# A change to a kernel

A Trainium2 kernel in raw Bass. Each change is traced through the code before it is run; then its result is given, and at the end why.

## The inputs

From the reference program:

~~~python
D_MODEL = 1024
BATCH = 1
SEQ = 128
DEPTH = 2
DEC_BATCH = 1
DEC_SEQ = 512
PAST_LEN = 128
GRID_W = 64
N_MIXERS = 2
N_MLA = (DEPTH + 1) // 2
N_CONV = DEPTH // 2
N_HEADS = 8
Q_LORA = 512
KV_LORA = 256
QK_NOPE = 128
QK_ROPE = 64
QK_DIM = QK_NOPE + QK_ROPE
V_DIM = 128
ROPE_THETA = 10000.0
CONV_WIDTH = 31
CONV_PAD = (CONV_WIDTH - 1) // 2
D_FF = ((8 * D_MODEL // 3 + 255) // 256) * 256
Q_BLOCK = 128
EPS = 1e-6
kernel_name = "hybrid_mla_conformer_diffusion_step"
_drawn_inputs = setup_inputs
def setup_inputs(seed: int = 0) -> dict:
    key = jax.random.key(seed)
    ks = iter(jax.random.split(key, 64))
    f32 = jnp.float32
    def w(shape, fan_in, mult=1.0):
        return jax.random.normal(next(ks), shape, f32) * (mult * fan_in ** -0.5)
    def gain(shape):
        return 1.0 + 0.02 * jax.random.normal(next(ks), shape, f32)
    def bias(shape):
        return 0.01 * jax.random.normal(next(ks), shape, f32)
    D = D_MODEL
    return {
        "x_prompt": jax.random.normal(next(ks), (BATCH, SEQ, D), f32),
        "x_sample": jax.random.normal(next(ks), (DEC_BATCH, DEC_SEQ, D), f32),
        "cache_ckv": jax.random.normal(next(ks), (DEC_BATCH, N_MLA, PAST_LEN, KV_LORA), f32),
        "cache_kpe": jax.random.normal(next(ks), (DEC_BATCH, N_MLA, PAST_LEN, QK_ROPE), f32),
        "c": jax.random.normal(next(ks), (DEC_BATCH, D), f32),
        "c_ctx": jax.random.normal(next(ks), (D,), f32),
        "w_mod": w((DEPTH, D, 6 * D), D, 0.5),
        "b_mod": bias((DEPTH, 6 * D)),
        "norm_mix": gain((DEPTH, D)),
        "norm_ffn": gain((DEPTH, D)),
        "mla_w_dq": w((N_MLA, D, Q_LORA), D),
        "mla_q_norm": gain((N_MLA, Q_LORA)),
        "mla_w_uq": w((N_MLA, Q_LORA, N_HEADS * QK_DIM), Q_LORA),
        "mla_w_dkv": w((N_MLA, D, KV_LORA + QK_ROPE), D),
        "mla_kv_norm": gain((N_MLA, KV_LORA)),
        "mla_w_ukv": w((N_MLA, KV_LORA, N_HEADS * (QK_NOPE + V_DIM)), KV_LORA),
        "mla_q_hnorm": gain((N_MLA, QK_DIM)),
        "mla_k_hnorm": gain((N_MLA, QK_DIM)),
        "mla_w_o": w((N_MLA, N_HEADS * V_DIM, D), N_HEADS * V_DIM),
        "conv_w_pw1": w((N_CONV, D, 2 * D), D),
        "conv_b_pw1": bias((N_CONV, 2 * D)),
        "conv_w_dw": w((N_CONV, CONV_WIDTH, D), CONV_WIDTH),
        "conv_b_dw": bias((N_CONV, D)),
        "conv_ln_g": gain((N_CONV, D)),
        "conv_ln_b": bias((N_CONV, D)),
        "conv_w_pw2": w((N_CONV, D, D), D),
        "conv_b_pw2": bias((N_CONV, D)),
        "ffn_w_gate": w((DEPTH, D, D_FF), D),
        "ffn_w_up": w((DEPTH, D, D_FF), D),
        "ffn_w_down": w((DEPTH, D_FF, D), D_FF),
    }
def setup_inputs(seed=0):
    import zlib
    import numpy as np
    out = dict(_drawn_inputs(seed))
    spreads = {}
    factors = {'cache_ckv': 6.065,
     'cache_kpe': 8.0,
     'b_mod': 4.171,
     'norm_mix': 2.968,
     'norm_ffn': 6.611,
     'mla_q_norm': 8.0,
     'mla_kv_norm': 2.949,
     'mla_q_hnorm': 8.0,
     'mla_k_hnorm': 8.0,
     'conv_b_pw1': 64.0,
     'conv_b_dw': 52.423,
     'conv_ln_g': 64.0,
     'conv_ln_b': 64.0,
     'conv_b_pw2': 64.0}
    for name, (base, spread) in spreads.items():
        noise = np.random.default_rng([zlib.crc32(name.encode()), seed]).standard_normal(out[name].shape)
        drawn = base * np.exp(spread * noise) if base else spread * noise
        out[name] = __import__('jax').numpy.asarray(drawn.astype(out[name].dtype))
    for name, factor in factors.items():
        out[name] = (out[name] * factor).astype(out[name].dtype)
    return out
~~~

## The kernel

This version passes the check below. Parts that the changes do not touch are left out, as marked.

~~~python
from contextlib import ExitStack
import numpy as np
import concourse.bass as bass
from concourse import mybir
P = 128
F32 = mybir.dt.float32
F32R = mybir.dt.float32r
I32 = mybir.dt.int32
ALU = mybir.AluOpType
ACT = mybir.ActivationFunctionType
CTX, LAT = 128, 512
TOK = CTX + LAT
PAST = 128
KEYS = CTX + PAST + LAT
D = 1024
KT = D // P
HALF = TOK // 2
HEADS, NOPE, ROPE, VD = 8, 128, 64, 128
QK = NOPE + ROPE
QL, KVL = 512, 256
QLT, KVT = QL // P, KVL // P
FF = 2816
FT = FF // P
TAPS, PAD = 31, 15
GRID_W = 64
THETA = 10000.0
EPS = 1e-6
# ... lines 28 to 31 left out
CHALF = (RUN + 1) // 2
DIAG_SLOTS = 15
QT = TOK // P
NKT = KEYS // P
DOWN_K = (8, 8, 6)
HW = TOK + 4
# ... lines 38 to 40 left out
HID_SLOTS = 10
UNIT = 2048
# ... lines 43 to 45 left out
V1 = {"b_mod": 0, "norm_mix": 96, "norm_ffn": 112}
# ... lines 47 to 51 left out
def rope_tables():
# ... lines 53 to 59 left out
    rot = np.zeros((P, P), np.float32)
    q = ROPE // 4
    for b in range(0, P, ROPE // 2):
        for i in range(q):
            rot[b + q + i, b + i] = -1.0
            rot[b + i, b + q + i] = 1.0
    return (np.concatenate([cos, cos]).astype(np.float32), np.concatenate([sin, sin]).astype(np.float32), rot)
COLG = 32
# ... lines 68 to 74 stand in the diff
MIDWAY = 4
FIRST_BG = 5
N_HALF = 2 * (12 - FIRST_BG)
BG_SLOTS = 6
BGW_ROUND = N_HALF * KT % BG_SLOTS
HOLD = 12
# ... lines 81 to 85 left out
def bg_sums(l, step):
    if l or step < 2:
        return (None, None)
    return {2: (0, 1), 3: (None, 2), 4: (None, 3)}.get(step, (step - 1, None))
# ... lines 90 to 98 stand in the diff
    o += [("qn", 0), ("rb", "ck"), ("pe", 0), "kpstat", ("kn", 0), "kprot", "ctxout", ("rot", 0), ("vt", 0)]
    o += [("hsum", 0), ("hst", 0), ("v", 0), ("rk", 0)]
    for h in range(HEADS):
        more = h + 1 < HEADS
# ... lines 103 to 119 left out
        for step, (kind, a, _) in enumerate(ffn_steps()):
# ... lines 121 to 144 left out
def program(nc, x_prompt, x_sample, cache_ckv, cache_kpe, c, c_ctx, w_mod, b_mod, norm_mix, norm_ffn,
# ... lines 146 to 150 left out
    const = {n: nc.inline_tensor(a, name=f"const_{n}").ap() for n, a in consts.items()}
    ctx = ExitStack()
    with ctx:
        base = (nc.sbuf_base + 63) // 64 * 64
        top = [base]
        def region(nbytes):
            at = top[0]
            top[0] += nbytes
            return at
        def sb(name, shape, at, dt=F32):
            return nc.alloc_sbuf_tensor_at(name, shape, dt, offset=at)
        R_X, R_HH, R_HL = region(KT * TOK * 4), region(KT * HW * 4), region(KT * HW * 4)
        R_HID = region(2 * HID_SLOTS * TOK * 4)
        R_RAW, R_WH, R_WL = region(2 * UNIT * 4), region(2 * UNIT * 4), region(2 * UNIT * 4)
        R_MOD = region(2 * 1024 * 4)
        R_T = [region(TOK * 4) for _ in range(8)]
        R_P, R_PE = region(4 * TOK * 4 + CTX * 4), region(2 * TOK * 4)
        X = sb("X", [P, KT, TOK], R_X)
        HH = sb("HH", [P, KT, HW], R_HH, F32R)
        HL = sb("HL", [P, KT, HW], R_HL, F32R)
        HIDH = sb("HIDH", [P, HID_SLOTS, TOK], R_HID, F32R)
        HIDL = sb("HIDL", [P, HID_SLOTS, TOK], R_HID + HID_SLOTS * TOK * 4, F32R)
# ... lines 173 to 183 stand in the diff
        BGACC = [sb(f"BGACC{i}", [P, 2, 512], R_P + 4096 * i) for i in range(2)]
        SQ = [sb(f"SQ{i}", [P, TOK], R_T[i]) for i in range(2)]
        TMP = [sb(f"TMP{i}", [P, TOK], R_T[2 + i]) for i in range(2)]
        ACTV = [sb(f"ACTV{i}", [P, TOK], R_T[4 + i]) for i in range(2)]
        SCALED = [TMP[0], TMP[1], SQ[0]]
        LNSQ = [SQ[0], SQ[1], TMP[0], TMP[1]]
        SUM = sb("SUM", [P, TOK], R_T[6])
        RSTD = sb("RSTD", [P, TOK], R_T[7])
        XROWS = sb("XROWS", [P, QT, D], R_HID)
        CROWS = sb("CROWS", [P, KVL + P], R_P)
        TAPROWS = sb("TAPROWS", [TAPS, D], R_P + 2048)
# ... lines 195 to 206 left out
        KPSQ = sb("KPSQ", [P, KEYS], R_P + 5120)
# ... lines 208 to 248 left out
        def small(name, shape, dt=F32):
            n = 4
            for s in shape[1:]:
                n *= s
            at = region((n + 31) // 32 * 32)
            return sb(name, shape, at, dt)
        EYE = small("EYE", [P, P])
        ROT = small("ROT", [P, P])
        ONES = small("ONES", [P, P])
        VT1 = small("VT1", [P, P])
        VT2 = small("VT2", [P, NV2])
# ... lines 260 to 265 stand in the diff
        GQK = small("GQK", [P, 1])
        BIAS0 = small("BIAS0", [P, 2, 2])
        RS = small("RS", [P, 4, 12])
# ... lines 269 to 271 left out
        LNSS = small("LNSS", [P, QT])
        HST = small("HST", [P, 12])
# ... lines 274 to 280 left out
        def sem(name):
            if name not in sems:
                sems[name] = ctx.enter_context(nc.semaphore(name))
            return sems[name]
        mm_done = sem("mm_done")
# ... lines 286 to 292 stand in the diff
            s = T[name] % 4
            return PS[:, 2 * s:2 * s + 2, :]
        def free_of(name):
            return tile_read[T[name] % 4]
        def filled(eng, name):
            eng.wait_ge(mm_done, T[name] + 1)
        def was_read(eng, name):
            eng.wait_ge(free_of(name), T[name] // 4 + 1)
# ... lines 301 to 310 left out
        def flat(ps):
            return ps.rearrange("p b n -> p (b n)")
# ... lines 313 to 358 left out
        LAST = {"dq": lambda n: ("dq", n[1] + 1), "dkv": lambda n: ("dkv", min(n[1] + 1, KVT)),
                "head": lambda n: ("vt", 0) if n[1] == 0 else ("pe" if n[1] % 2 == 0 else "qn", n[1]), "wo": lambda n: ("wo", n[1] + 1),
                "gate": lambda n: ("gate", n[1], n[2] + 1), "up": lambda n: ("up", n[1], n[2] + 1),
                "down": lambda n: ("down", n[1], n[2], n[3] + 1), "glu": lambda n: ("b", n[1]),
# ... lines 363 to 369 stand in the diff
            DIAGS[n] = ndiag
            ndiag += NKT if isinstance(n, tuple) else QT
        SQ_BASE, nsq = {}, 0
        for n, tiles in (("mix0", KT), ("cq", QLT), ("ck", KVT), ("ffn0", KT), ("mix1", KT), ("ln", KT), ("ffn1", KT)):
# ... lines 374 to 376 left out
        APPLY = {"mix0": 0, "ffn0": 1, "mix1": 2, "ln": 3, "ffn1": 4}
        n_vec, n_late = [0], [0]
        block = ctx.enter_context(nc.Block())
        @block.sync
        def _(sp):
            def vec(dst, src):
                sp.dma_start(dst, src).then_inc(sem("vec_landed"), 16)
                n_vec[0] += 16
            def late(dst, src):
                sp.dma_start(dst, src).then_inc(sem("late_landed"), 16)
                n_late[0] += 16
            rows = lambda a: a.rearrange("(r p) -> r p", p=P)
            vector = lambda a: a.rearrange("l n -> (l n)")
            sp.dma_start(EYE[:], const["eye"]).then_inc(sem("eye_landed"), 16)
# ... lines 391 to 393 left out
            for n, a in (("q_norm", q_norm), ("kv_norm", kv_norm), ("b_pw1", b_pw1), ("b_dw", b_dw),
                         ("ln_g", ln_g), ("ln_b", ln_b), ("b_pw2", b_pw2), ("c", c)):
                r = rows(vector(a))
                vec(ROWS2[V2[n]:V2[n] + r.shape[0], :], r)
            vec(ROWS2[V2["c_ctx"]:V2["c_ctx"] + KT, :], rows(c_ctx))
            for n, a in (("gq", q_hn), ("gk", k_hn)):
# ... lines 400 to 421 stand in the diff
                    was_read(sp, "ctxout")
                    sp.dma_start(new_ckv[0, 0], CKOUT[:, 0:KVL]).then_inc(sem("stored"), 16)
                    sp.dma_start(new_kpe[0, 0], CKOUT[:, KVL:]).then_inc(sem("stored"), 16)
            for a, b in Y_GROUPS:
                was_read(sp, ("y", b - 1))
                ys = slice(a * P, b * P)
                sp.dma_start(y_prompt[0][:, ys], YROWS[:, 0, ys]).then_inc(sem("y_stored"), 16)
                sp.dma_start(y_sample[0].rearrange("(t p) d -> p t d", p=P)[:, :, ys], YROWS[:, 1:QT, ys]).then_inc(sem("y_stored"), 16)
            sp.wait_ge(sem("stored"), 32)
# ... lines 431 to 438 stand in the diff
                pool.dma_start(QP[1][0:ROPE, :], PEGL[ROPE:P, :]).then_inc(sem("qp_moved"), 16)
            filled(pool, ("dkv", 1))
            for i in range(N_ROWS * KT):
# ... lines 442 to 444 left out
                pool.dma_start(MODA[i % ROW_SLOTS][:], w_mod[0, k * P:(k + 1) * P, 2 * D + j * 512:2 * D + (j + 1) * 512]).then_inc(moda_landed[i % ROW_SLOTS], 16)
# ... lines 446 to 451 left out
            def half_rows(i):
                j, k = divmod(i, KT)
                l, c0 = divmod(FIRST_BG * D + j * 512, 6 * D)
                pool.dma_start(BGW[i % BG_SLOTS][:], w_mod[l, k * P:(k + 1) * P, c0:c0 + 512]).then_inc(bgw_landed[i % BG_SLOTS], 16)
# ... lines 456 to 472 left out
            for k in range(KT // 2):
                pool.wait_ge(sem("sq_made"), SQ_BASE["ln"] + 2 * k + 2)
                a, b = LNSQ[2 * k % 4][:], LNSQ[2 * k % 4 + 1][:]
                nc.gpsimd.tensor_tensor(a, a, b, ALU.add).then_inc(sem("ln_pair"), 1)
        @block.tensor
        def _(pe):
            mm = nc.tensor.matmul
            n_unit = [0]
            def begin(name):
                n = T[name]
                if n >= 4:
                    pe.wait_ge(tile_read[n % 4], n // 4)
                return tile2(name)
# ... lines 486 to 502 left out
            def unscaled(name, w, a, wait, between, used=None):
                ps = begin(name)
                o = [ps[:, 0, 0:HALF], ps[:, 1, 0:SHIFTS]]
                for k in range(KT):
                    wait(k)
# ... lines 508 to 515 left out
            def product(name, w, a, kt, step, xh, xl, n=HALF, between=None):
                ps = begin(name)
                o = halves(ps, n)
                for k in range(kt):
                    wa = a + k * step
                    ins = split3(o, w[0][:, wa:wa + P], w[1][:, wa:wa + P],
                                 [(xh[:, k, i * n:(i + 1) * n], xl[:, k, i * n:(i + 1) * n]) for i in range(2)],
                                 k == 0, k == kt - 1)
# ... lines 524 to 530 stand in the diff
                    for j in range(2):
                        wa = k * 256 + j * P
                        ins = split3(halves(ps[j]), w[0][:, wa:wa + P], w[1][:, wa:wa + P],
                                     [(xh[:, k, i * HALF:(i + 1) * HALF], xl[:, k, i * HALF:(i + 1) * HALF]) for i in range(2)],
# ... lines 535 to 540 stand in the diff
            def half_sum(ps, j, c):
                if c < 4:
                    for s in range(2):
                        ins = mm(ps[:, 0, 2 * c + s:2 * c + s + 1], BGACC[j % 2][:, s, c * P:(c + 1) * P], ONES[:, 0:1],
# ... lines 545 to 547 left out
            def hold_clock(ps, steps):
                for _ in range(steps):
                    mm(ps[:, 1, 384:512], EYE[:], ONES[:], start=True, stop=True)
            def stat(n, before=0, after=0):
                ps = begin(("stat", n))
                hold_clock(ps, before)
                pe.wait_ge(sem("sq_added"), NORMS[n])
                for t in range(QT):
                    ins = mm(ps[:, 0, t:t + 1], SUM[:, t * P:(t + 1) * P], ONES[:, 0:1], start=True, stop=True)
                ins.then_inc(mm_done, 1)
                hold_clock(ps, after)
                return ps
            def spread(name, diags, first):
                ps = begin(name)
                for t, d in enumerate(diags):
                    pe.wait_ge(sem("diag_ready"), first + t + 1)
                    ins = mm(flat(ps)[:, t * P:(t + 1) * P], ONES[:], d, start=True, stop=True)
                ins.then_inc(mm_done, 1)
# ... lines 566 to 613 stand in the diff
            w = unit_begin(("dkv", 0))
            product(("dkv", 0), w, 0, KT, 256, HH, HL).then_inc(mm_done, 1)
            stat("cq")
            product(("dkv", 1), w, P, KT, 256, HH, HL).then_inc(mm_done, 1)
            spread(("rb", "cq"), diagn, DIAGS["cq"])
            w = unit_begin(("dkv", 2))
            product(("dkv", 2), w, 0, KT, P, HH, HL).then_inc(mm_done, 1)
# ... lines 621 to 627 left out
            def rotate_keys():
                ps = begin("kprot")
                pe.wait_ge(sem("kpg_ready"), 1)
                mm(ps[:, 0, :], ROT[:], KPSQ[:, KEYS - LAT:KEYS], start=True, stop=True).then_inc(mm_done, 1)
            def cache_rows():
# ... lines 633 to 635 left out
                tr(ps[:, 0, KVL:KVL + ROPE], KPRAW[0:ROPE, 0:CTX], EYE[0:ROPE, 0:ROPE]).then_inc(mm_done, 1)
            def queries(h):
# ... lines 638 to 641 left out
                product(("qn", h), w, 0, QLT, P, CQH, CQL).then_inc(mm_done, 1)
                if h == 0:
                    spread(("rb", "ck"), diagn, DIAGS["ck"])
                if h % 2 == 0:
                    product(("pe", h), w, 1024, QLT, P, CQH, CQL).then_inc(mm_done, 1)
            def keys(h):
# ... lines 648 to 650 left out
                product(("kn", h), (WH[:, s, :], WL[:, s, :]), 512, KVT, 256, CKH, CKL, n=KEYS // 2).then_inc(mm_done, 1)
            def rotate_queries(h):
                if h % 2 == 0:
                    ps = begin(("rot", h))
                    was_read(pe, ("pe", h))
                    mm(ps[:, 0, :], ROT[:], PEG[:, CTX:TOK], start=True, stop=True).then_inc(mm_done, 1)
# ... lines 657 to 687 left out
                pe.wait_ge(sem("pick_made"), 1)
# ... lines 689 to 910 left out
        def _(act):
# ... lines 912 to 914 left out
            def round_units(upto):
                while n_hi[0] <= min(upto, len(units) - 1):
                    u = n_hi[0]
                    act.wait_ge(raw_landed[u % 2], landed[u])
                    if u >= 2:
                        filled(act, unit_last[u - 2])
                    n = units[u][1]
                    A(WH[:, u % 2, 0:n], RAW[:, u % 2, 0:n], ACT.Copy).then_inc(hi_done, 1)
                    n_hi[0] += 1
            def square(norm, m, src, tiles=KT):
                before = NORMS[norm] - (tiles - 1)
                need = before + (max(m - 2, 1) if m >= 2 else 0)
                if need:
                    act.wait_ge(sem("sq_added"), need)
                dst = SQ[m % 2][:] if len(src.shape) == 2 else row2(SQ[m % 2][:])
                A(dst, src, ACT.Square).then_inc(sem("sq_made"), 1)
            def spread_copy(name, dst, n):
                filled(act, name)
                A(dst[:, 0:n * P], flat(tile2(name))[:, 0:n * P], ACT.Copy).then_inc(free_of(name), 1)
            def first_copy(n, dst, j, base=None):
# ... lines 935 to 941 left out
                ins.then_inc(free_of(n), 1)
            def apply(norm, l, half, between=None):
                for k in range(KT):
                    act.wait_ge(sem("t_ready"), KT * APPLY[norm] + k + 1)
                    if norm in FIRST:
                        if k < KT - 1:
                            act.wait_ge(sem("g_used"), (KT - 1) * FIRST[norm] + k + 1)
                        else:
                            filled(act, ("b", 0) if norm == "mix1" else ("gate", l, 1))
                    for a, b, s in SEGS:
                        ins = A(HH[:, k, a:b], SCALED[k % 3][:, a:b], ACT.Identity,
                                bias=MODV[:, l, s, 24 * half + k:24 * half + k + 1])
                    ins.then_inc(sem("part_hi"), 1)
                    if between is not None:
                        between(k)
            def gained(norm, m, l, half):
                if m == 0:
                    A(HH[:, :, TOK:TOK + 2], MODV[:, l, :, 24 * half:24 * half + KT].rearrange("p s k -> p k s"),
                      ACT.Copy).then_inc(sem("shift_hi"), 1)
                for a, b, s in SEGS:
# ... lines 962 to 983 stand in the diff
                filled(act, ("dq", m))
                square("cq", m, tile2(("dq", m))[:, :, 0:HALF], QLT)
                A(row2(CQRAW[:, m, :]), tile2(("dq", m))[:, :, 0:HALF], ACT.Copy).then_inc(free_of(("dq", m)), 1)
            round_units(U[("dkv", 0)] + 1)
            for m in range(KVT):
                filled(act, ("dkv", m))
                square("ck", m, tile2(("dkv", m))[:, :, 0:HALF], KVT)
                A(row2(CKRAW[:, m, :]), tile2(("dkv", m))[:, :, 0:HALF], ACT.Copy).then_inc(free_of(("dkv", m)), 1)
            spread_copy(("rb", "cq"), RSTD, QT)
            round_units(U[("dkv", 2)] + 1)
            for m in range(QLT):
                act.wait_ge(sem("cq_t"), m + 1)
                A(CQH[:, m, :], TMP[m % 2][:], ACT.Copy).then_inc(sem("cq_hi"), 1)
# ... lines 997 to 1001 left out
            ins.then_inc(free_of(n), 1)
            was_read(act, n)
            was_read(act, "late")
            A(KPSQ[:], KPRAW[:], ACT.Square).then_inc(sem("kpsq_ready"), 1)
            def queries(h):
# ... lines 1007 to 1010 left out
                A(row2(QSQ[:]), tile2(n)[:, :, 0:HALF], ACT.Square).then_inc(sem("q_squared"), 1)
                A(row2(QNH[:]), tile2(n)[:, :, 0:HALF], ACT.Copy, scale=GQK[:, 0:1]).then_inc(sem("qn_hi"), 1)
                if h % 2 == 0:
                    n = ("pe", h)
                    filled(act, n)
                    A(row2(PESQ[:]), tile2(n)[:, :, 0:HALF], ACT.Square).then_inc(sem("pe_sq"), 1)
            keys2 = lambda r: r.rearrange("p (b t) -> p b t", b=2)
            def keys(h):
# ... lines 1019 to 1021 left out
                A(keys2(KNH[:]), tile2(n)[:, :, 0:KEYS // 2], ACT.Copy).then_inc(sem("kn_hi"), 1)
            def values_across(h):
                n = ("vt", h)
                filled(act, n)
                A(keys2(VT[:]), tile2(n)[:, :, 0:KEYS // 2], ACT.Copy).then_inc(free_of(n), 1)
# ... lines 1027 to 1118 left out
            def ffn(l):
# ... lines 1120 to 1125 left out
                for step, (kind, a, f0) in enumerate(ffn_steps()):
                    rows = bg_steps(l, step)
# ... lines 1128 to 1213 left out
                A(LNSQ[i % 4][:], Y[:, i, :], ACT.Square).then_inc(sem("sq_made"), 1)
            spread_copy(("rb", "ln"), RSTD, QT)
            for k in range(KT):
                act.wait_ge(sem("t_ready"), KT * APPLY["ln"] + k + 1)
# ... lines 1218 to 1232 left out
        def _(dve):
            V = nc.vector
            n_lo, n_add, n_chain, n_t, n_part, n_bg = [0], [0], [0], [0], [0], [0]
            def link(ins):
                n_chain[0] += 1
                ins.then_inc(sem("dve_chain"), 1)
                dve.wait_ge(sem("dve_chain"), n_chain[0])
            def split_units(upto):
                while n_lo[0] <= min(upto, len(units) - 1):
                    u = n_lo[0]
                    dve.wait_ge(hi_done, u + 1)
                    n = units[u][1]
                    V.tensor_tensor(WL[:, u % 2, 0:n], RAW[:, u % 2, 0:n], WH[:, u % 2, 0:n].bitcast(F32),
                                    ALU.subtract).then_inc(lo_done, 1)
                    n_lo[0] += 1
            def add_sum(m, a, b):
                if n_add[0] and m > 1:
                    dve.wait_ge(sem("sq_added"), n_add[0])
                V.tensor_tensor(SUM[:], a if m == 1 else SUM[:], b, ALU.add).then_inc(sem("sq_added"), 1)
                n_add[0] += 1
            def add_square(norm, m, tiles=KT):
                base = SQ_BASE[norm]
                dve.wait_ge(sem("sq_made"), base + m + 1)
                if m >= 1:
                    add_sum(m, SQ[0][:], SQ[m % 2][:])
# ... lines 1258 to 1265 left out
                                                op0=ALU.add, op1=ALU.mult))
            def norm(n, dim):
                filled(dve, ("stat", n))
                s = ("stat", n)
# ... lines 1270 to 1285 stand in the diff
                src = tile2(n)[:, 0, 0:2 * tiles].rearrange("p (k s) -> p k s", s=2)
                at = 8 * j + t0
                b = VT1[:, V1["b_mod"] + 48 * l + at:V1["b_mod"] + 48 * l + at + tiles]
                for s in range(2):
                    ins = V.tensor_tensor(MODV[:, l, s, at:at + tiles], src[:, :, s], b, ALU.add)
                ins.then_inc(free_of(n), 1)
# ... lines 1292 to 1294 left out
            def mod_gains(l, j):
                if j in (1, 4):
                    g0 = V1["norm_mix" if j == 1 else "norm_ffn"] + KT * l
                    for s in range(2):
                        ins = V.scalar_tensor_tensor(out=GAIN[:, l, j // 4, s, :], in0=MODV[:, l, s, 8 * j:8 * j + 8], scalar=1.0,
                                                     in1=VT1[:, g0:g0 + KT], op0=ALU.add, op1=ALU.mult)
                    link(ins)
# ... lines 1302 to 1318 left out
            def gain_low(norm, m, l, half):
                if m == 0:
                    dve.wait_ge(sem("shift_hi"), FIRST[norm] + 1)
                    V.tensor_tensor(HL[:, :, TOK:TOK + 2], MODV[:, l, :, 24 * half:24 * half + KT].rearrange("p s k -> p k s"),
                                    HH[:, :, TOK:TOK + 2].bitcast(F32), ALU.subtract)
                dve.wait_ge(sem("g_hi"), KT * FIRST[norm] + m + 1)
                for a, b, s in SEGS:
                    ins = V.scalar_tensor_tensor(out=HL[:, m, a:b], in0=X[:, m, a:b], scalar=GAIN[:, l, half, s, m:m + 1],
                                                 in1=HH[:, m, a:b].bitcast(F32), op0=ALU.mult, op1=ALU.subtract)
                ins.then_inc(sem("g_ready"), 1)
# ... lines 1329 to 1335 stand in the diff
                        dve.wait_ge(sem("h_ready"), KT * APPLY[norm_name] + k - 2)
                    for a, b, s in SEGS:
                        ins = V.scalar_tensor_tensor(out=SCALED[k % 3][:, a:b], in0=X[:, k, a:b], scalar=GAIN[:, l, half, s, k:k + 1],
                                                     in1=RSTD[:, a:b], op0=ALU.mult, op1=ALU.mult)
                    ins.then_inc(sem("t_ready"), 1)
# ... lines 1341 to 1356 stand in the diff
                filled(dve, n)
                for bank, a, b, t, s in PSEGS:
                    g = MODV[:, l, s, 8 * which + m:8 * which + m + 1]
                    ins = V.scalar_tensor_tensor(out=X[:, m, t:t + b - a], in0=tile2(n)[:, bank, a:b], scalar=g,
                                                 in1=X[:, m, t:t + b - a], op0=ALU.mult, op1=ALU.add)
                ins.then_inc(free_of(n), 1)
            V.memset(SC[:], 0.0).then_inc(sem("sc_zero"), 1)
            link(V.memset(KPSS[:], 0.0))
            V.memset(ONES[:], 1.0).then_inc(sem("ones_set"), 1)
# ... lines 1366 to 1386 stand in the diff
            ps = tile2("late")
# ... lines 1388 to 1400 stand in the diff
                add_square("cq", m, QLT)
            split_units(U[("dkv", 0)] + 1)
            for m in range(KVT):
# ... lines 1404 to 1410 left out
            def query_scale(m):
# ... lines 1412 to 1414 left out
                V.scalar_tensor_tensor(out=TMP[m % 2][:], in0=CQRAW[:, m, :], scalar=g, in1=RSTD[:],
                                       op0=ALU.mult, op1=ALU.mult).then_inc(sem("cq_t"), 1)
# ... lines 1417 to 1423 left out
            dve.wait_ge(sem("cq_ready"), QLT)
            norm("ck", KVL)
            def queries(h):
                n = ("qn", h)
                dve.wait_ge(sem("qn_hi"), h + 1)
                V.scalar_tensor_tensor(out=row2(QNL[:]), in0=tile2(n)[:, :, 0:HALF], scalar=GQK[:, 0:1],
                                       in1=row2(QNH[:]).bitcast(F32), op0=ALU.mult, op1=ALU.subtract).then_inc(free_of(n), 1)
                if h % 2 == 0:
# ... lines 1432 to 1435 left out
                    V.tensor_scalar(row2(PEG[:]), tile2(n)[:, :, 0:HALF], VT2[:, V2["gq_pe"]:V2["gq_pe"] + 1], None,
                                    ALU.mult).then_inc(free_of(n), 1)
            def keys(h):
# ... lines 1439 to 1441 left out
                V.tensor_tensor(k2(KNL[:]), tile2(n)[:, :, 0:KEYS // 2], k2(KNH[:]).bitcast(F32),
                                ALU.subtract).then_inc(free_of(n), 1)
# ... lines 1444 to 1508 left out
            late = KPSQ[:, KEYS - LAT:KEYS]
# ... lines 1510 to 1572 left out
            def residuals(name, l, which, norm_name, step=None):
                nl, half = {"ffn0": (0, 1), "mix1": (1, 0), "ffn1": (1, 1), None: (0, 0)}[norm_name]
# ... lines 1575 to 1597 left out
            def ffn(l):
# ... lines 1599 to 1605 left out
                for step, (kind, a, f0) in enumerate(ffn_steps()):
                    if kind == "pair":
                        rows, sums = bg_steps(l, step), bg_sums(l, step)
# ... lines 1609 to 1653 left out
            def gated(i):
                if i == 0:
                    dve.wait_ge(sem("gated_first"), 1)
                else:
# ... lines 1658 to 1667 left out
                    ins.then_inc(free_of(n), 1)
# ... lines 1669 to 1683 left out
            def joined(i):
                n = ("cv", i)
                filled(dve, n)
                for bank, a, b, t in CSEGS:
                    at = a + bank * CHALF
                    ins = V.tensor_tensor(Y[:, i, t:t + b - a], tile2(n)[:, bank, a:b], YACC[i % 2][:, at:at + b - a], ALU.add)
                ins.then_inc(free_of(n), 1)
# ... lines 1691 to 1704 left out
            for s in range(2):
                link(V.tensor_tensor(GB[:, s, :], MODV[:, 1, s, 16:24], VT2[:, V2["b_pw2"]:V2["b_pw2"] + KT], ALU.mult))
            filled(dve, "mu")
            for i in range(KT):
# ... lines 1709 to 1720 stand in the diff
                                       in1=RSTD[:], op0=ALU.mult, op1=ALU.mult).then_inc(sem("t_ready"), 1)
            ln_scale(0)
            for k in range(KT):
                if k + 1 < KT:
# ... lines 1725 to 1756 left out
~~~

## The check

Each version is built for the chip and then run in the instruction-level simulator with its race detector on. The run must end, and the outputs must be finite and agree with the reference within bounds. A version can fail by a data race, a semaphore race, a deadlock, NaN or inf, wrong values, a read of memory that it has not written, or a refusal by the build. The simulator fills memory that was never written with NaN and refuses most reads of bytes that still belong to an earlier tile.

## Change 1, to the kernel above

~~~diff
--- before.py
+++ after.py
@@ -68,7 +68,6 @@
 GROUPS = P // COLG
 N_ROWS = 6
 ROW_SLOTS = 4
-MOD_SLOTS = KT
 RB_STEP = 0
 GLU_RB_STEP = 6
 EARLY_DIAGS = 8
@@ -90,9 +89,9 @@
 LAST_DOWN = (1, len(DOWN_K) - 1)
 Y_GROUPS = ((0, 4), (4, 7), (7, 8))
 def tile_order():
-    o = ["vec"] + [("x", k) for k in range(KT)]
+    o = [("x", k) for k in range(KT)] + ["vec"]
     norm = lambda n: [("stat", n), ("rb", n)]
-    o += [("stat", "mix0"), ("rb", "mix0"), "late", "mrow", "mods"]
+    o += [("stat", "mix0"), "late", ("mrow", 0), ("rb", "mix0"), ("mods", 0), ("mrow", 1), ("mods", 1)]
     o += [("dq", m) for m in range(QLT)]
     o += [("dkv", 0), ("stat", "cq"), ("dkv", 1), ("rb", "cq"), ("dkv", 2), ("stat", "ck")]
     even = lambda h, n: [(n, h)] if h % 2 == 0 else []
@@ -173,11 +172,12 @@
         RAW = sb("RAW", [P, 2, UNIT], R_RAW)
         WH = sb("WH", [P, 2, UNIT], R_WH, F32R)
         WL = sb("WL", [P, 2, UNIT], R_WL, F32R)
-        MODS_A = sb("MODS_A", [P, 5, 2 * D], R_HH)
-        MODS_B = sb("MODS_B", [P, 2, 2 * D], R_HID + 32768)
-        MODS_C = sb("MODS_C", [P, 2 * D], R_MOD)
-        MODS = [MODS_A[:, i] for i in range(5)] + [MODS_B[:, i] for i in range(2)] + [MODS_C[:]]
-        MROW = sb("MROW", [P, 512], R_T[2])
+        HALF_H = KT // 2 * HW * 4
+        mods_at = [[R_HH, R_HH + 4096, R_HL, R_HL + 4096, R_MOD, R_MOD + 4096, R_RAW + UNIT * 4, R_RAW + UNIT * 4 + 4096],
+                   [R_HH + HALF_H, R_HH + HALF_H + 4096, R_HL + HALF_H, R_HL + HALF_H + 4096]
+                   + [R_HID + 32768 + 4096 * i for i in range(4)]]
+        MODS = [[sb(f"MODS{h}_{k}", [P, 2, 512], at) for k, at in enumerate(row)] for h, row in enumerate(mods_at)]
+        MROW = sb("MROW", [P, 512], R_T[5])
         MODA = [sb(f"MODA{i}", [P, 512], (R_WH, R_WL)[i // 2] + (i % 2 * UNIT + 1536) * 4) for i in range(ROW_SLOTS)]
         MROWA = sb("MROWA", [P, 512], R_HH + 7 * TOK * 4)
         BGW = [sb(f"BGW{i}", [P, 512], R_MOD + 2048 * i if i < 4 else R_P + 8192 + 2048 * (i - 4)) for i in range(BG_SLOTS)]
@@ -260,6 +260,7 @@
         WTAP = small("WTAP", [P, KT, TAPS])
         SC = small("SC", [P, KT, COLG])
         PICK = small("PICK", [P, 2])
+        PICK2 = small("PICK2", [P, 2, 2])
         MODV = small("MODV", [P, 2, 2, 48])
         GAIN = small("GAIN", [P, 2, 2, 2, KT])
         GB = small("GB", [P, 2, KT])
@@ -286,7 +287,7 @@
         tile_read = [sem(f"tile_read{i}") for i in range(4)]
         raw_landed = [sem(f"raw_landed{i}") for i in range(2)]
         hi_done, lo_done = sem("hi_done"), sem("lo_done")
-        mods_landed = [sem(f"mods_landed{i}") for i in range(MOD_SLOTS)]
+        mods_landed = [[sem(f"mods_landed{h}_{k}") for k in range(KT)] for h in range(2)]
         moda_landed = [sem(f"moda_landed{i}") for i in range(ROW_SLOTS)]
         bgw_landed = [sem(f"bgw_landed{i}") for i in range(BG_SLOTS)]
         def tile2(name):
@@ -363,7 +364,7 @@
                 "pw2": lambda n: ("pw2", n[1] + 1)}
         unit_last = [LAST[u[0][0]](u[0]) for u in units]
         NORMS, DIAGS, nsum, ndiag = {}, {}, 0, 0
-        for n, adds in (("mix0", KT), ("cq", QLT), ("ck", KVT), ("ffn0", KT), ("mix1", KT), ("mu", KT), ("ffn1", KT)):
+        for n, adds in (("cq", QLT), ("ck", KVT), ("ffn0", KT), ("mix1", KT), ("mu", KT), ("ffn1", KT)):
             nsum += adds - 1
             NORMS[n] = nsum
         for n in ["mix0", "cq", "ck"] + [("rk", h) for h in range(HEADS)] + ["ffn0", "mix1", "ln", "ffn1"]:
@@ -400,22 +401,23 @@
                 vec(ROWS2[V2[n]:V2[n] + 1, :], a[0:1, 0:NOPE])
                 for i in range(2):
                     vec(ROWS2[V2[n + "_pe"]:V2[n + "_pe"] + 1, i * ROPE:(i + 1) * ROPE], a[0:1, NOPE:QK])
-            late(ROT[:], const["rot"])
-            late(TAPROWS[:], w_dw[0])
-            late(CROWS[:, 0:KVL], cache_ckv[0, 0])
-            for i in range(2):
-                late(CROWS[:, KVL + i * ROPE:KVL + (i + 1) * ROPE], cache_kpe[0, 0])
             for i, (name, _, pieces) in enumerate(units):
                 if name == ("head", 0):
-                    filled(sp, "mods")
+                    filled(sp, ("mods", 1))
                     sp.dma_start(COS[:], const["cos"]).then_inc(sem("rope_landed"), 16)
                     sp.dma_start(SIN[:], const["sin"]).then_inc(sem("rope_landed"), 16)
                 if name == ("wo", 0):
                     filled(sp, ("rk", HEADS - 1))
                 if i >= 2:
                     sp.wait_ge(lo_done, i - 1)
-                else:
-                    sp.wait_ge(mods_landed[(3, KT - 1)[i]], 16)
+                elif i == 1:
+                    late(ROT[:], const["rot"])
+                    late(TAPROWS[:], w_dw[0])
+                    late(CROWS[:, 0:KVL], cache_ckv[0, 0])
+                    for j in range(2):
+                        late(CROWS[:, KVL + j * ROPE:KVL + (j + 1) * ROPE], cache_kpe[0, 0])
+                    filled(sp, ("mrow", 0))
+                    sp.wait_ge(mods_landed[1][KT // 2], 16)
                 for view, src in pieces:
                     sp.dma_start(view(RAW[:, i % 2, :]), src).then_inc(raw_landed[i % 2], 16)
                 if name == ("head", 2):
@@ -431,8 +433,11 @@
             sp.wait_ge(sem("y_stored"), 32 * len(Y_GROUPS))
         @block.gpsimd
         def _(pool):
-            for k in range(KT):
-                pool.dma_start(MODS[k], w_mod[0, k * P:(k + 1) * P, 0:2 * D]).then_inc(mods_landed[k], 16)
+            pool.wait_ge(sem("x_landed"), 32)
+            for h in range(2):
+                for k in range(KT):
+                    w = w_mod[0, k * P:(k + 1) * P, 0:2 * D].rearrange("p (c n) -> p c n", c=2)
+                    pool.dma_start(MODS[h][k][:], w[:, :, h * 512:(h + 1) * 512]).then_inc(mods_landed[h][k], 16)
             def move_low(h):
                 pool.wait_ge(sem("qp_low"), h // 2 + 1)
                 pool.dma_start(QP[0][ROPE:P, :], PEGL[0:ROPE, :]).then_inc(sem("qp_moved"), 16)
@@ -524,7 +529,7 @@
                     if between is not None and k < kt - 1:
                         between(k)
                 return ins
-            def pair(names, w, xh, xl, wait):
+            def pair(names, w, xh, xl, wait, between=None):
                 ps = [begin(n) for n in names]
                 for k in range(KT):
                     wait(k)
@@ -535,6 +540,8 @@
                                      k == 0, k == KT - 1)
                         if k == KT - 1:
                             ins.then_inc(mm_done, 1)
+                        if between is not None:
+                            between(k, j)
             def half_begin(j):
                 pe.wait_ge(sem("bgw_used"), KT * (j + 1))
                 return begin(("mh", j))
@@ -566,48 +573,66 @@
             diagn = [DIAGN[:, t, :] for t in range(QT)]
             tr = nc.tensor.transpose
             pe.wait_ge(sem("eye_landed"), 16)
+            pe.wait_ge(sem("ones_set"), 1)
+            for k in range(KT):
+                ps = begin(("x", k))
+                if k == 0:
+                    hold_clock(ps, HOLD)
+                    pe.wait_ge(sem("x_landed"), 32)
+                    pe.wait_ge(sem("x_last"), 16)
+                for t in range(QT):
+                    ins = tr(flat(ps)[:, t * P:(t + 1) * P], XROWS[:, t, k * P:(k + 1) * P], EYE[:])
+                ins.then_inc(mm_done, 1)
+            ps = begin("vec")
             pe.wait_ge(sem("vec_landed"), n_vec[0])
-            pe.wait_ge(sem("ones_set"), 1)
-            ps = begin("vec")
             tr(ps[:, 0, 0:P], ROWS[:], EYE[:])
             tr(ps[:, 0, P:P + NV2], ROWS2[:], EYE[0:NV2, 0:NV2]).then_inc(mm_done, 1)
-            pe.wait_ge(sem("x_landed"), 32)
+            ps = begin(("stat", "mix0"))
             for k in range(KT):
-                ps = begin(("x", k))
+                pe.wait_ge(sem("sq_made"), SQ_BASE["mix0"] + k + 1)
                 for t in range(QT):
-                    ins = tr(ps[:, t // 3, (t % 3) * P:(t % 3 + 1) * P], XROWS[:, t, k * P:(k + 1) * P], EYE[:])
+                    c = KT * t + k
+                    ins = mm(ps[:, 0, c:c + 1], LNSQ[k % 4][:, t * P:(t + 1) * P], ONES[:, 0:1], start=True, stop=True)
+                ins.then_inc(sem("mix_summed") if k < KT - 1 else mm_done, 1)
+            ps = begin("late")
+            pe.wait_ge(sem("late_landed"), n_late[0])
+            for k in range(KT):
+                tr(ps[:, 0, k * TAPS:(k + 1) * TAPS], TAPROWS[:, k * P:(k + 1) * P], EYE[0:TAPS, 0:TAPS])
+            for j in range(KVT + 1):
+                ins = tr(ps[:, 1, j * P:(j + 1) * P], CROWS[:, j * P:(j + 1) * P], EYE[:])
+            ins.then_inc(mm_done, 1)
+            def first_rows(h):
+                rows = begin(("mrow", h))
+                for k in range(KT):
+                    pe.wait_ge(mods_landed[h][k], 16)
+                    for c in range(2):
+                        g = 2 * (k % 2) + c
+                        ins = mm(rows[COLG * g:COLG * (g + 1), 0, :], SC[:, k, :], MODS[h][k][:, c, :],
+                                 start=(k < 2), stop=(k >= KT - 2))
                 ins.then_inc(mm_done, 1)
+            def turn_first(h):
+                ps = begin(("mods", h))
+                pe.wait_ge(sem("pick_made"), 2)
+                was_read(pe, ("mrow", h))
+                for i in range(4):
+                    ins = mm(ps[:, 0, 4 * i:4 * i + 4], MROW[:, i * P:(i + 1) * P], PICK2[:].rearrange("p c s -> p (c s)"),
+                             start=True, stop=True)
+                ins.then_inc(mm_done, 1)
+                return ps
+            def second_half(k, j):
+                if (k, j) == (1, 1):
+                    first_rows(1)
+                if (k, j) == (2, 0):
+                    turn_first(1)
             pe.wait_ge(sem("sc_ready"), 2)
-            def late_rows():
-                pe.wait_ge(sem("late_landed"), n_late[0])
-                ps = begin("late")
-                for k in range(KT):
-                    tr(ps[:, 0, k * TAPS:(k + 1) * TAPS], TAPROWS[:, k * P:(k + 1) * P], EYE[0:TAPS, 0:TAPS])
-                for j in range(KVT + 1):
-                    ins = tr(ps[:, 1, j * P:(j + 1) * P], CROWS[:, j * P:(j + 1) * P], EYE[:])
-                ins.then_inc(mm_done, 1)
-            rows = begin("mrow")
-            for k in range(KT):
-                if k == KT // 2:
-                    stat("mix0")
-                if k == KT - 2:
-                    spread(("rb", "mix0"), diagn, DIAGS["mix0"])
-                    late_rows()
-                pe.wait_ge(mods_landed[k], 16)
-                for i in range(4):
-                    ins = mm(rows[COLG * i:COLG * (i + 1), 0, :], SC[:, k, :], MODS[k][:, i * 512:(i + 1) * 512],
-                             start=(k == 0), stop=(k == KT - 1))
-            ins.then_inc(mm_done, 1)
-            ps = begin("mods")
-            was_read(pe, "mrow")
-            for i in range(4):
-                ins = tr(ps[:, 0, i * P:(i + 1) * P], MROW[:, i * P:(i + 1) * P], EYE[:])
-            ins.then_inc(mm_done, 1)
+            first_rows(0)
+            spread(("rb", "mix0"), diagn, DIAGS["mix0"])
+            hold_clock(turn_first(0), HOLD)
             h_wait = lambda n: (lambda k: pe.wait_ge(sem("h_ready"), KT * n + k + 1))
             for m in range(0, QLT, 2):
                 w = unit_begin(("dq", m))
                 if m == 0:
-                    pair([("dq", 0), ("dq", 1)], w, HH, HL, h_wait(APPLY["mix0"]))
+                    pair([("dq", 0), ("dq", 1)], w, HH, HL, h_wait(APPLY["mix0"]), second_half)
                     continue
                 for j in range(2):
                     product(("dq", m + j), w, j * P, KT, 256, HH, HL).then_inc(mm_done, 1)
@@ -962,22 +987,29 @@
                     ins = A(HH[:, m, a:b], X[:, m, a:b], ACT.Copy, scale=GAIN[:, l, half, s, m:m + 1])
                 ins.then_inc(sem("g_hi"), 1)
             act.dma_start(XROWS[:, 0, :], x_prompt[0]).then_inc(sem("x_landed"), 16)
-            act.dma_start(XROWS[:, 1:QT, :], x_sample[0].rearrange("(t p) d -> p t d", p=P)).then_inc(sem("x_landed"), 16)
+            act.dma_start(XROWS[:, 1:3, :], x_sample[0, 0:2 * P].rearrange("(t p) d -> p t d", p=P)).then_inc(sem("x_landed"), 16)
+            act.dma_start(XROWS[:, 3:QT, :], x_sample[0, 2 * P:LAT].rearrange("(t p) d -> p t d", p=P)).then_inc(sem("x_last"), 16)
+            act.wait_ge(sem("ones_set"), 1)
+            A(HST[:, 0:1], ONES[:, 0:1], ACT.Silu)
+            for k in range(KT):
+                was_read(act, ("x", k))
+                if k >= 4:
+                    act.wait_ge(sem("mix_summed"), k - 3)
+                A(LNSQ[k % 4][:], X[:, k, :], ACT.Square).then_inc(sem("sq_made"), 1)
             was_read(act, "vec")
             act.wait_ge(sem("sc_zero"), 1)
             A(SC[:, :, 0], VT2[:, V2["c_ctx"]:V2["c_ctx"] + KT], ACT.Silu).then_inc(sem("sc_ready"), 1)
             A(SC[:, :, 1], VT2[:, V2["c"]:V2["c"] + KT], ACT.Silu).then_inc(sem("sc_ready"), 1)
-            for k in range(KT):
-                was_read(act, ("x", k))
-                square("mix0", k, X[:, k, :])
-            spread_copy(("rb", "mix0"), RSTD, QT)
+            round_units(0)
             filled(act, "late")
             ps = tile2("late")
             A(CKH[:, :, CTX:CTX + PAST], ps[:, 1, 0:KVL].rearrange("p (j t) -> p j t", j=KVT), ACT.Copy).then_inc(sem("cache_hi"), 1)
-            round_units(0)
-            filled(act, "mrow")
-            A(MROW[:], tile2("mrow")[:, 0, :], ACT.Copy).then_inc(free_of("mrow"), 1)
-            apply("mix0", 0, 0)
+            def first_row_copy(h):
+                filled(act, ("mrow", h))
+                A(MROW[:], tile2(("mrow", h))[:, 0, :], ACT.Copy).then_inc(free_of(("mrow", h)), 1)
+            first_row_copy(0)
+            spread_copy(("rb", "mix0"), RSTD, QT)
+            apply("mix0", 0, 0, lambda k: first_row_copy(1) if k == KT // 2 - 1 else None)
             for m in range(QLT):
                 if m % 2 == 0:
                     round_units(U[("dq", m)] + 1)
@@ -1270,16 +1302,32 @@
                 V.tensor_scalar(RS[:, 0, 0:QT], tile2(s)[:, 0, 0:QT], 1.0 / dim, EPS, ALU.mult, ALU.add).then_inc(free_of(s), 1)
                 was_read(dve, s)
                 inverse_root()
+            def column_sums(n, parts):
+                n = ("stat", n)
+                filled(dve, n)
+                V.tensor_reduce(out=LNSS[:], in_=tile2(n)[:, 0, 0:QT * parts].rearrange("p (t k) -> p t k", k=parts),
+                                op=ALU.add, axis=mybir.AxisListType.X).then_inc(free_of(n), 1)
+                was_read(dve, n)
+                link(V.tensor_scalar(RS[:, 0, 0:QT], LNSS[:], 1.0 / D, EPS, ALU.mult, ALU.add))
+                inverse_root()
             def inverse_root():
                 rsqrt(QT)
                 for t in range(QT):
                     V.tensor_scalar(DIAGN[:, t, :], EYE[:], RS[:, 1, t:t + 1], None, ALU.mult).then_inc(sem("diag_ready"), 1)
-            def first_chunk(ch):
-                src = tile2("mods")[:, 0, :].rearrange("p (i g c) -> p g i c", i=4, g=GROUPS)[:, 2 * ch:2 * ch + 2]
-                b = VT1[:, V1["b_mod"] + 8 * ch:V1["b_mod"] + 8 * ch + KT].rearrange("p (g i) -> p g i", g=2)
+            def first_half(h):
+                n, k = ("mods", h), slice(4 * h, 4 * h + 4)
+                filled(dve, n)
+                src = tile2(n)[:, 0, 0:16].rearrange("p (i c s) -> p s c i", i=4, c=2)
+                by_part = lambda r: r.rearrange("p (c k) -> p c k", c=2)[:, :, k]
                 for s in range(2):
-                    ins = V.tensor_tensor(MODV[:, 0, s, 8 * ch:8 * ch + KT].rearrange("p (g i) -> p g i", g=2), src[:, :, :, s], b, ALU.add)
-                return ins
+                    ins = V.tensor_tensor(by_part(MODV[:, 0, s, 0:2 * KT]), src[:, s], by_part(VT1[:, V1["b_mod"]:V1["b_mod"] + 2 * KT]),
+                                          ALU.add)
+                ins.then_inc(free_of(n), 1)
+                was_read(dve, n)
+                for s in range(2):
+                    ins = V.scalar_tensor_tensor(out=GAIN[:, 0, 0, s, k], in0=by_part(MODV[:, 0, s, 0:2 * KT])[:, 1], scalar=1.0,
+                                                 in1=VT1[:, V1["norm_mix"]:V1["norm_mix"] + KT][:, k], op0=ALU.add, op1=ALU.mult)
+                link(ins)
             def mod_read_chunk(n, ch, t0, tiles):
                 l, j = divmod(ch, 6)
                 filled(dve, n)
@@ -1329,7 +1377,7 @@
             def scaled_first(n, dst, src):
                 was_read(dve, n)
                 V.tensor_tensor(dst[:], src[:], RSTD[:], ALU.mult).then_inc(sem("first_scaled"), 1)
-            def apply(norm_name, l, half, midway=None):
+            def apply(norm_name, l, half, midway=None, second=None):
                 was_read(dve, ("rb", norm_name))
                 def scale(k):
                     if k >= 3:
@@ -1341,16 +1389,20 @@
                     n_t[0] += 1
                 scale(0)
                 for k in range(KT):
-                    if k + 1 < KT:
+                    ahead = k + 1 < KT and not (second is not None and k + 1 == KT // 2)
+                    if ahead:
                         scale(k + 1)
                     n_part[0] += 1
-                    dve.wait_ge(sem("t_ready"), n_t[0] - (k + 1 < KT))
+                    dve.wait_ge(sem("t_ready"), n_t[0] - ahead)
                     dve.wait_ge(sem("part_hi"), n_part[0])
                     for a, b, s in SEGS:
                         ins = V.scalar_tensor_tensor(out=HL[:, k, a:b], in0=SCALED[k % 3][:, a:b],
                                                      scalar=MODV[:, l, s, 24 * half + k:24 * half + k + 1],
                                                      in1=HH[:, k, a:b].bitcast(F32), op0=ALU.add, op1=ALU.subtract)
                     ins.then_inc(sem("h_ready"), 1)
+                    if second is not None and k + 1 == KT // 2:
+                        second()
+                        scale(k + 1)
                     if midway is not None and k == MIDWAY:
                         midway()
             def residual(n, m, l, which):
@@ -1366,21 +1418,20 @@
             dve.wait_ge(sem("eye_landed"), 16)
             V.tensor_reduce(out=PICK[:], in_=EYE[:].rearrange("p (g c) -> p c g", g=GROUPS)[:, 0:2, :],
                             op=ALU.add, axis=mybir.AxisListType.X).then_inc(sem("pick_made"), 1)
+            V.tensor_reduce(out=PICK2[:], in_=EYE[:].rearrange("p (e c n) -> p c n e", e=2, c=2)[:, :, 0:2, :],
+                            op=ALU.add, axis=mybir.AxisListType.X).then_inc(sem("pick_made"), 1)
+            for k in range(KT):
+                n = ("x", k)
+                filled(dve, n)
+                V.tensor_copy(X[:, k, :], flat(tile2(n))[:, 0:TOK]).then_inc(free_of(n), 1)
             filled(dve, "vec")
             ps = tile2("vec")
             V.tensor_copy(VT1[:], ps[:, 0, 0:P])
             V.tensor_copy(VT2[:], ps[:, 0, P:P + NV2]).then_inc(free_of("vec"), 1)
-            for k in range(KT):
-                n = ("x", k)
-                filled(dve, n)
-                V.tensor_copy(X[:, k, 0:3 * P], tile2(n)[:, 0, 0:3 * P])
-                V.tensor_copy(X[:, k, 3 * P:TOK], tile2(n)[:, 1, 0:2 * P]).then_inc(free_of(n), 1)
-                if k >= 1:
-                    add_square("mix0", k - 1)
-            add_square("mix0", KT - 1)
+            split_units(0)
             was_read(dve, "vec")
             link(V.tensor_tensor(GQK[:], VT2[:, V2["gq"]:V2["gq"] + 1], VT2[:, V2["gk"]:V2["gk"] + 1], ALU.mult))
-            norm("mix0", D)
+            column_sums("mix0", KT)
             filled(dve, "late")
             V.tensor_copy(WTAP[:].rearrange("p k t -> p (k t)"), tile2("late")[:, 0, 0:KT * TAPS])
             dve.wait_ge(sem("cache_hi"), 1)
@@ -1388,13 +1439,8 @@
             V.tensor_tensor(CKL[:, :, CTX:CTX + PAST], ps[:, 1, 0:KVL].rearrange("p (j t) -> p j t", j=KVT),
                             CKH[:, :, CTX:CTX + PAST].bitcast(F32), ALU.subtract)
             V.tensor_copy(KPRAW[:, CTX:CTX + PAST], ps[:, 1, KVL:KVL + P]).then_inc(free_of("late"), 1)
-            split_units(0)
-            filled(dve, "mods")
-            first_chunk(0)
-            first_chunk(1).then_inc(free_of("mods"), 1)
-            was_read(dve, "mods")
-            mod_gains(0, 1)
-            apply("mix0", 0, 0)
+            first_half(0)
+            apply("mix0", 0, 0, second=lambda: first_half(1))
             for m in range(QLT):
                 if m % 2 == 0:
                     split_units(U[("dq", m)] + 1)
@@ -1709,12 +1755,7 @@
                 V.scalar_tensor_tensor(out=row2(Y[:, i, :]), in0=tile2("mu")[:, :, 0:HALF], scalar=-1.0 / D,
                                        in1=row2(Y[:, i, :]), op0=ALU.mult, op1=ALU.add).then_inc(sem("y_centred"), 1)
             V.tensor_copy(MAX8[:, 0:1], tile2("mu")[:, 0, 0:1]).then_inc(free_of("mu"), 1)
-            filled(dve, ("stat", "ln"))
-            V.tensor_reduce(out=LNSS[:], in_=tile2(("stat", "ln"))[:, 0, 0:QT * KT // 2].rearrange("p (t k) -> p t k", k=KT // 2),
-                            op=ALU.add, axis=mybir.AxisListType.X).then_inc(free_of(("stat", "ln")), 1)
-            was_read(dve, ("stat", "ln"))
-            link(V.tensor_scalar(RS[:, 0, 0:QT], LNSS[:], 1.0 / D, EPS, ALU.mult, ALU.add))
-            inverse_root()
+            column_sums("ln", KT // 2)
             was_read(dve, ("rb", "ln"))
             def ln_scale(k):
                 V.scalar_tensor_tensor(out=SCALED[k % 3][:], in0=Y[:, k, :], scalar=VT2[:, V2["ln_g"] + k:V2["ln_g"] + k + 1],
~~~

### Trace

1. The diff in order.
- MOD_SLOTS is dropped. tile_order becomes x0..7 = 0..7, vec 8, stat mix0 9, late 10, mrow0 11, rb mix0 12, mods0 13, mrow1 14, mods1 15, dq0 16, dq1 17.
- MODS becomes 2×8 tiles of 4096 bytes; MROW moves to R_T[5]; PICK2 is added; mods_landed becomes 2×8.
- NORMS loses mix0.
- SP: `late` loads move under i == 1, which also gains waits. Pool: 16 loads behind x_landed.
- PE: `pair` gains `between`; the prologue is rewritten, with column sums of LNSQ and row sums in two halves.
- ACT: split x loads, Silu warm-up, LNSQ squares, two MROW copies.
- DVE: column_sums, first_half, `apply(second=)`, PICK2, x copies first.

2. Does mm_done follow T? PE issues x0..7, vec, stat, late, first_rows(0), rb, turn_first(0), then `pair`. Inside it, mrow1 is issued after (1,1) and mods1 after (2,0); dq0 and dq1 increment only at k = 7. The counts are 1..8, 9, 10, 11, 12, 13, 14, 15, 16, 17, 18, each T+1.

3. Slots (T % 4).
- dq0 waits tile_read[0] ≥ 4: x0, x4, vec, rb. dq1 waits tile_read[1] ≥ 4: x1, x5, stat, mods0.
- mrow1 is on slot 2 behind x2, x6, late. mods1 is on slot 3 behind x3, x7, mrow0.
- All those reads are issued without needing dq0 or dq1. The two open dq groups sit in slots 0 and 1, so starts in slots 2 and 3 clear no bits of theirs.

4. Deadlock around `second`? DVE issues scale(0..3) and HL 0..3. At k = 3, `ahead` is 0, so it waits t_ready 4 and part_hi 4, then enters first_half(1), which needs mm_done 16. PE at (1,1) needs h_ready 2 and the MODS1 loads; at (2,0) it needs h_ready 3 and the read of mrow1. ACT copies mrow1 after part k = 3, which needs t_ready 4, and scale(3) needs only h_ready 1. All of that precedes first_half(1). Then scale(4) gives t_ready 5 and ACT goes on. At k = 4, scale(5) makes n_t 6 and the wait is 5. The chain has no cycle.

5. Deadlock earlier? ACT squares 4..7 need mix_summed 1..4, from PE after vec; begin("vec") needs x0 and x4 read. DVE copies all x, then vec, then waits hi_done 1 in split_units(0); ACT reaches round_units(0) after was_read vec, already given. SP issues unit 0 unconditionally, then the `late` loads before its wait on mrow0; PE's wait on late_landed is therefore met. Pool waits only on x_landed.

6. MODS overlays. HALF_H = 4·644·4 = 10304. Half 0 takes bytes 0..8192 of HH and HL, inside rows k = 0..3; half 1 takes 10304..18496, inside rows 4..7. ACT writes HH rows 0..3 after first_row_copy(0) waited on mrow0, and row 4 after first_row_copy(1) waited on mrow1. DVE writes HL after part_hi, so the same waits cover it. R_HID+32768..49152 is above XROWS (20480) and is the range the old MODS_B held. RAW slot 1 holds MODS0_6 and _7; `filled(sp, ("mrow", 0))` stands before unit 1's load. COS and SIN wait for mods1.

7. Values. Partition e·64+c·32+s of mrow holds the sum over k of parity e for part c. `start=(k < 2)` opens each quadrant once: g 0,1 at k = 0 and g 2,3 at k = 1. The Trainium skill's PSUM page makes groups in different quadrants of one bank independent. PICK2[p,c,s] sums EYE over e, so the product with MROW adds both parities. Columns 4i+2c+s are read as "p (i c s) -> p s c i" and land at tile 4h+i of part c; the source slice h·512 agrees. GAIN uses part 1, the scale.

8. Column sums. c = 8t+k covers 0..39, each a complete product, and DVE reduces 40 columns by k = 8 into LNSS. The inc on the reduction and was_read precede the read of LNSS, and `link` covers RS. "ln" passes KT//2 = 4, as its old lines did.

9. LNSQ reuse: square 4 waits mix_summed 1, square 7 waits 4. DVE writes TMP[0] as SCALED only after filled stat.
- Removing mix0 makes NORMS["cq"] = 3, and square("cq", 0) waits on nothing from sq_added. Is SQ[0] still being read as SCALED[2]? filled(dq0) implies all eight h_ready, after both readers. SUM has no earlier user here.
- sq_made still gets 8 increments, matching SQ_BASE.

10. MROW: the second copy waits mm_done 15, beyond mods0's 14, so turn_first(0) has read it. PE waits was_read before each turn. ACTV, at the same bytes, serves the later FFN. Where ROWS and ROWS2 lie is left out; squares may now run before vec is transposed, and the printed lines show no clash.

11. x: t = 0..3 fill bank 0 and t = 4 begins bank 1, so no transpose crosses a bank. PE waits x_landed 32 and x_last 16, covering all five tiles. hold_clock writes bank 1 columns 384..511; in mods0's slot DVE reads only bank 0, so the banks differ. EYE and ONES are waited for.

12. The Silu warm-up writes HST after ones_set; HST's consumers come much later. SC is waited through sc_ready 2 before first_rows(0). pick_made 2 precedes the use of PICK2, and its later wait of 1 stays met by the same in-order engine. New SBUF is 32 bytes; the full total cannot be formed from printed lines.

13. Halves of MODV: DVE writes tiles 4..7 and 12..15 while ACT's biases for k ≥ 4 sit behind t_ready 5, issued after first_half(1)'s link. No stale bias results.

14. No fault was found. The riskiest access is HH row 4 written over MODS1, closed by `filled(act, ("mrow", h))` in first_row_copy(1). Left-out placements of ROWS and names are the remaining doubt. The forecast is that it will pass.

Verdict before the run: it passes the check (chance of passing: 81 in 100).

### Result

The version passed the check. It also gave the right result on a Trainium2 chip.

## Why change 1 passed

A near version failed with a semaphore race:

~~~text
SemaphoreRace: Pool (I-450) waits for semaphore $141 x_landed >= 32, which can be met by Activation (I-12941) (incremented it to 16), Activation (I-12942) (incremented it to 32) and also by Activation (I-12942) (incremented it to 32), Activation (I-12943) (incremented it to 48): on hardware the wait may pass after either.
~~~

From that version to this one:

~~~diff
--- before.py
+++ after.py
@@ -174,5 +174,5 @@
         WL = sb("WL", [P, 2, UNIT], R_WL, F32R)
         HALF_H = KT // 2 * HW * 4
-        mods_at = [[R_HH, R_HH + 4096, R_HL, R_HL + 4096, R_MOD, R_MOD + 4096, R_HID + 20480, R_HID + 24576],
+        mods_at = [[R_HH, R_HH + 4096, R_HL, R_HL + 4096, R_MOD, R_MOD + 4096, R_RAW + UNIT * 4, R_RAW + UNIT * 4 + 4096],
                    [R_HH + HALF_H, R_HH + HALF_H + 4096, R_HL + HALF_H, R_HL + HALF_H + 4096]
                    + [R_HID + 32768 + 4096 * i for i in range(4)]]
@@ -417,4 +417,5 @@
                     for j in range(2):
                         late(CROWS[:, KVL + j * ROPE:KVL + (j + 1) * ROPE], cache_kpe[0, 0])
+                    filled(sp, ("mrow", 0))
                     sp.wait_ge(mods_landed[1][KT // 2], 16)
                 for view, src in pieces:
@@ -578,5 +579,6 @@
                 if k == 0:
                     hold_clock(ps, HOLD)
-                    pe.wait_ge(sem("x_landed"), 48)
+                    pe.wait_ge(sem("x_landed"), 32)
+                    pe.wait_ge(sem("x_last"), 16)
                 for t in range(QT):
                     ins = tr(flat(ps)[:, t * P:(t + 1) * P], XROWS[:, t, k * P:(k + 1) * P], EYE[:])
@@ -986,6 +988,6 @@
                 ins.then_inc(sem("g_hi"), 1)
             act.dma_start(XROWS[:, 0, :], x_prompt[0]).then_inc(sem("x_landed"), 16)
-            for t in (1, 3):
-                act.dma_start(XROWS[:, t:t + 2, :], x_sample[0, (t - 1) * P:(t + 1) * P].rearrange("(t p) d -> p t d", p=P)).then_inc(sem("x_landed"), 16)
+            act.dma_start(XROWS[:, 1:3, :], x_sample[0, 0:2 * P].rearrange("(t p) d -> p t d", p=P)).then_inc(sem("x_landed"), 16)
+            act.dma_start(XROWS[:, 3:QT, :], x_sample[0, 2 * P:LAT].rearrange("(t p) d -> p t d", p=P)).then_inc(sem("x_last"), 16)
             act.wait_ge(sem("ones_set"), 1)
             A(HST[:, 0:1], ONES[:, 0:1], ACT.Silu)
~~~

The new `pool.wait_ge(sem("x_landed"), 32)` is the easiest place to break. Here only two DMAs raise `x_landed`, the prompt load and `XROWS[:, 1:3, :]`, 16 each, so 32 is the full total and both must have landed. The load of `XROWS[:, 3:QT, :]` has its own `sem("x_last")`. PE waits `x_landed` 32 and `x_last` 16 before transposing all five row tiles.

The near version put all three loads on `x_landed`, 48 in all, while Pool still waited for 32. Its message names Activation (I-12941), (I-12942) and (I-12943): 32 can be reached by different pairs of increments. The deciding rule comes from the message: a wait that different increments can meet is a race, when an increment it did not count is ordered neither after the wait nor after the increments it counted. The Trainium skill's DMA page supports it: DMAs in flight that share a semaphore can fill each other's count, so a wait below the total does not say which load landed.

The old kernel also raised `x_landed` by two loads, and its only printed wait, on PE, was for the total. The Pool wait is new in this change; in the near version, with the load split in three on one semaphore, it lay below the total. In the near version the Pool wait paces loads whose tiles lie outside `XROWS`, so no wrong data from that race is visible in print; the near version on a chip is not run.

The trace in hindsight. The forecast was right. Step 11 came nearest: "PE waits x_landed 32 and x_last 16, covering all five tiles". But step 5 only noted that "Pool waits only on x_landed" and never counted the increments on it; two times 16 equals the 32 waited for, so the closing fact was missed.



Step 10 rested on the left-out placement of ROWS and ROWS2, step 12 on left-out HST consumers. The passes in the simulator and on the chip give no sign of a clash there; the placements themselves stay unseen.

To carry over. When a load is split into more DMAs, total the increments on its semaphore and check every waiter on every engine: for a wait below the total, the DMAs it leaves out need their own semaphore, unless their increments are ordered after the wait or after the increments it counts.
